# A change to a kernel

A Trainium2 kernel in raw Bass. Each change is traced through the code before it is run; then its result is given, and at the end why.

## The inputs

From the reference program:

~~~python
D_MODEL = 1024
BATCH = 1
SEQ = 128
DEPTH = 2
DEC_BATCH = 1
DEC_SEQ = 128
PAST_LEN = 128
GRID_W = 64
N_LAYERS_A = (DEPTH + 1) // 2
N_LAYERS_B = DEPTH // 2
A_HEADS = 8
A_DQK = 128
A_DV = 256
A_QK = A_HEADS * A_DQK
A_VW = A_HEADS * A_DV
A_IN_COLS = 2 * A_QK + 2 * A_VW + 4 * A_HEADS
A_CONV = 5
A_CHUNK = 64
B_CONV = 31
D_FF = 3584
N_EXPERTS = 8
TOP_K = 2
EPS = 1e-6
POS_THETA = 10000.0
kernel_name = 'hybrid_mlstm_conformer_diffusion_step'
_drawn_inputs = setup_inputs
def setup_inputs(seed: int = 0) -> dict:
    key = jax.random.key(seed)
    ks = jax.random.split(key, 32)
    nrm = lambda k, shape, s: jax.random.normal(k, shape, jnp.float32) * s
    gain = lambda k, shape: 1.0 + nrm(k, shape, 0.02)
    D = D_MODEL
    return {
        'x_prompt': nrm(ks[0], (BATCH, SEQ, D), 1.0),
        'x_sample': nrm(ks[1], (DEC_BATCH, DEC_SEQ, D), 1.0),
        'state_C': nrm(ks[2], (DEC_BATCH, N_LAYERS_A, 2, A_HEADS, A_DQK, A_DV), 0.5),
        'state_n': nrm(ks[3], (DEC_BATCH, N_LAYERS_A, 2, A_HEADS, A_DQK), 0.5),
        'state_m': nrm(ks[4], (DEC_BATCH, N_LAYERS_A, 2, A_HEADS), 1.0),
        'c': nrm(ks[5], (DEC_BATCH, D), 1.0),
        'c_ctx': nrm(ks[6], (D,), 1.0),
        'w_ada': nrm(ks[7], (DEPTH, D, 6 * D), 0.5 * D ** -0.5),
        'b_ada': nrm(ks[8], (DEPTH, 6 * D), 0.02),
        'norm_mix': gain(ks[9], (DEPTH, D)),
        'norm_ffn': gain(ks[10], (DEPTH, D)),
        'a_w_in': nrm(ks[11], (N_LAYERS_A, D, A_IN_COLS), D ** -0.5),
        'a_w_conv': nrm(ks[12], (N_LAYERS_A, A_CONV, 2 * A_QK), A_CONV ** -0.5),
        'a_b_gate': jnp.array([0.0, 3.0, 0.0, 3.0], jnp.float32)[None, :, None]
                    + nrm(ks[13], (N_LAYERS_A, 4, A_HEADS), 0.1),
        'a_gn': gain(ks[14], (N_LAYERS_A, A_VW)),
        'a_w_out': nrm(ks[15], (N_LAYERS_A, A_VW, D), A_VW ** -0.5),
        'b_w_pw1': nrm(ks[16], (N_LAYERS_B, D, 2 * D), D ** -0.5),
        'b_w_dw': nrm(ks[17], (N_LAYERS_B, B_CONV, D), B_CONV ** -0.5),
        'b_b_dw': nrm(ks[18], (N_LAYERS_B, D), 0.02),
        'b_norm': gain(ks[19], (N_LAYERS_B, D)),
        'b_w_pw2': nrm(ks[20], (N_LAYERS_B, D, D), D ** -0.5),
        'ff_w1': nrm(ks[21], (N_LAYERS_A, D, 2 * D_FF), D ** -0.5),
        'ff_w2': nrm(ks[22], (N_LAYERS_A, D_FF, D), D_FF ** -0.5),
        'moe_router': nrm(ks[23], (N_LAYERS_B, D, N_EXPERTS), D ** -0.5),
        'moe_w1': nrm(ks[24], (N_LAYERS_B, N_EXPERTS, D, 2 * D_FF), D ** -0.5),
        'moe_w2': nrm(ks[25], (N_LAYERS_B, N_EXPERTS, D_FF, D), D_FF ** -0.5),
        'norm_out': gain(ks[26], (D,)),
    }
def setup_inputs(seed=0):
    import zlib
    import numpy as np
    out = dict(_drawn_inputs(seed))
    spreads = {}
    factors = {'state_C': 4.525,
     'state_n': 8.0,
     'state_m': 6.698,
     'norm_ffn': 4.118,
     'a_gn': 6.973,
     'b_b_dw': 8.0,
     'b_norm': 6.695,
     'norm_out': 2.791}
    for name, (base, spread) in spreads.items():
        noise = np.random.default_rng([zlib.crc32(name.encode()), seed]).standard_normal(out[name].shape)
        drawn = base * np.exp(spread * noise) if base else spread * noise
        out[name] = __import__('jax').numpy.asarray(drawn.astype(out[name].dtype))
    for name, factor in factors.items():
        out[name] = (out[name] * factor).astype(out[name].dtype)
    return out
~~~

## The kernel

This version passes the check below. Parts that the changes do not touch are left out, as marked.

~~~python
import numpy as np
import concourse.bass as bass
from concourse import mybir
from contextlib import ExitStack
P = 128
D = 1024
KD = D // P
G = 2
T = G * P
HEADS = 8
DV = 256
DVA = DV + 1
DIR = 2
FF = 3584
FC = FF // P
EXPERTS = 8
# ... lines 17 to 20 left out
ROWS = 32 * (DIR - 1) + HEADS
BIG = 1e30
SLOTS = 7
STAGE = 3072
MIX = 2048
ADA_TILES = 4
# ... lines 27 to 67 left out
ST_MOE = ST_PW2 + N_PW2
ROW = 512
GROUPS = FF // ROW
GC = ROW // P
PER = STAGE // ROW
EXPERT_ROWS = []
# ... lines 74 to 82 left out
GATHER_ROW = 156
CUT = 3
CUTS = len(EXPERT_ROWS) // CUT
W_BUFS = 4
FF_CUTS = 2 * FC
FRONT = CUT * ROW // P
def behind(row):
    return min(row // CUT + W_BUFS, CUTS)
# ... lines 91 to 103 left out
C_DESC = C_MASK + DIR * P
C_EPS = C_DESC + G * EXPERTS
C_TRI = C_EPS + 1
C_IOTA = C_TRI + P
# ... lines 108 to 114 stand in the diff
    ALU = mybir.AluOpType
    ACT = mybir.ActivationFunctionType
    X = mybir.AxisListType.X
    ctx = ExitStack()
    with ctx:
        def sb(name, *shape):
            return ctx.enter_context(nc.sbuf_tensor(name, list(shape), f32))
        def sem(name):
            return ctx.enter_context(nc.semaphore(name))
        ring = sb("ring", P, SLOTS, STAGE)
        x = sb("x", P, G, D)
        xn = sb("xn", P, G, D)
        hT = sb("hT", P, KD, T)
        gate_b = sb("gate_b", P, G * D)
        so = sb("so", P, 2 * HEADS, T)
        vec = sb("vec", P, V_ALL)
        cst = sb("cst", P, C_ALL)
        rc = sb("rc", ROWS, 4)
        wg = so[:, :, :].rearrange("p c t -> p (c t)")[:, 0:KD * 2 * ROWS].rearrange("p (k w r) -> p k w r", k=KD, w=2)
        wr = sb("wr", P, KD, EXPERTS)
        silu_c = sb("silu_c", P, KD, 32)
        ce = sb("ce", P, KD * G)
        cd = sb("cd", P, KD * G)
        mod = sb("mod", P, 12, KD, G)
        scl = sb("scl", P, 4, KD, G)
        ss = sb("ss", P, G)
        rstd = sb("rstd", P, G)
        mean = sb("mean", P, G)
        half = sb("half", P, G)
# ... lines 144 to 154 stand in the diff
            n = int(np.prod(shape))
            a = work[0:rows, at[0]:at[0] + n]
            at[0] += n
            assert at[0] <= WORK
            if len(shape) == 1:
                return a
            names = "abcd"[:len(shape)]
            return a.rearrange(f"p ({' '.join(names)}) -> p {' '.join(names)}",
                               **{k: v for k, v in zip(names, shape)})
# ... lines 164 to 167 left out
        row = carve(8, P, rows=ROWS)
        nat = carve(8, P, rows=ROWS)
        col = carve(6, ROWS)
# ... lines 171 to 206 left out
        xi = carve(D)
        y_sb = carve(D)
# ... lines 209 to 213 left out
        sel = carve(G, EXPERTS)
        place = carve(G, EXPERTS)
        spill = carve(G, EXPERTS)
# ... lines 217 to 222 stand in the diff
        gain_out = work[:, 0:D]
        th = carve(ROW)
        sg = carve(ROW)
        hid_tok = carve(ROW)
        more = OVER + 1
# ... lines 228 to 233 stand in the diff
        ones = cst[:, C_ONE:C_ONE + P]
        mask = cst[:, C_MASK:C_MASK + DIR * P].rearrange("p (d t) -> p d t", d=DIR)
        desc = cst[:, C_DESC:C_DESC + G * EXPERTS].rearrange("p (g e) -> p g e", g=G)
        eps = cst[:, C_EPS:C_EPS + 1]
        tri = cst[:, C_TRI:C_TRI + P]
        iota = cst[:, C_IOTA:C_IOTA + P]
        htok = xn
        first.close()
        def part(name, *shape):
            return ctx.enter_context(nc.sbuf_tensor(name, list(shape), f32r))
        w_hi, w_lo = part("w_hi", P, W_BUFS, CUT * ROW), part("w_lo", P, W_BUFS, CUT * ROW)
        hg = part("hg", P, 2, KD, P)
        hg_hi, hg_lo = hg[:, 0, :, :], hg[:, 1, :, :]
        hid = part("hid", P, 4, ROW)
        hid_hi, hid_lo = hid[:, 0:2, :], hid[:, 2:4, :]
        hT_hi = hg[:, :, :, :].rearrange("p a k t -> p (a k t)").rearrange("p (k t) -> p k t", t=T)
        hT_lo = [hid[:, 2:4, :].rearrange("p a (k t) -> p (a k) t", t=T), part("hT_lo", P, KD // 2, T)[:, :, :]]
        og_hi, og_lo = (a.rearrange(n).rearrange("p (s c t) -> p s c t", s=4, c=2)
                        for a, n in ((hg[:, :, :, :], "p a k t -> p (a k t)"), (hid[:, :, :], "p a n -> p (a n)")))
# ... lines 253 to 258 stand in the diff
        no_in = sem("no_in")
        loaded = [sem(f"loaded{i}") for i in range(SLOTS)]
        stage_used = sem("stage_used")
# ... lines 262 to 285 left out
        u_done, e_done, act_done = sem("u_done"), sem("e_done"), sem("act_done")
# ... lines 287 to 292 left out
        sel_ready, pos_psum, plan_ready = sem("sel_ready"), sem("pos_psum"), sem("plan_ready")
        htok_psum, htok_ready0, htok_ready1 = sem("htok_psum"), sem("htok_ready0"), sem("htok_ready1")
        gathered, hg_hi_ready, hg_ready, y_ready = sem("gathered"), sem("hg_hi_ready"), sem("hg_ready"), sem("y_ready")
# ... lines 296 to 301 stand in the diff
        hid_turned, hid_hi_ready, hid_ready = sem("hid_turned"), sem("hid_hi_ready"), sem("hid_ready")
        block = ctx.enter_context(nc.Block())
        def slot(n):
            return n % SLOTS
# ... lines 306 to 317 left out
        def _(sp):
            def load(src, base, count, width, first=0):
                def one(n, row, j):
                    sp.wait_ge(stage_used, n - SLOTS + 1)
                    sp.dma_start(ring[:, slot(base + j), 0:width],
                                 src[bass.ds(row, 1), :, :].rearrange("o p n -> (o p) n")
                                 ).then_inc(loaded[slot(base + j)], 16)
                turns = count // SLOTS
                if turns > 1:
                    with sp.Fori(0, turns) as i:
                        for j in range(SLOTS):
                            one(i * SLOTS + (base + j), i * SLOTS + (first + j), j)
                else:
                    turns = 0
                for j in range(turns * SLOTS, count):
                    one(base + j, first + j, j)
            sp.dma_start(vec[:, :], vecs).then_inc(vec_in, 16)
            for n in range(SLOTS):
                if n == 2:
                    sp.dma_start(x[:, :, :], x_in).then_inc(x_in_s, 16)
                    sp.dma_start(gate[:, 1, :], pos).then_inc(pos_in, 16)
                    sp.dma_start(cst[:, :], consts).then_inc(cst_in, 16)
                sp.dma_start(ring[:, n, 0:MIX], mix[n]).then_inc(loaded[n], 16)
            load(mix, SLOTS, ST_FF - SLOTS, MIX, SLOTS)
            load(ff, ST_FF, FC, STAGE)
            load(mix, ST_PW1, ST_MOE - ST_PW1, MIX, ST_FF)
            def expert_stage(m, row, j):
                sp.dma_start(ring[:, slot(ST_MOE + j), :], moe[bass.ds(row, 1), :, :].rearrange("o p n -> (o p) n")
                             ).then_inc(loaded[slot(ST_MOE + j)], 16)
# ... lines 347 to 365 stand in the diff
            pool.memset(half[:, :], -0.5)
            pool.memset(silu_c[:, :, :], 0.0).then_inc(silu_zero, 1)
            pool.memset(vaug[:, :, :, DV:DVA], 1.0).then_inc(memsets, 1)
# ... lines 369 to 376 left out
            def norm_root(q):
                pool.wait_ge(ss_ready, q + 1)
                pool.wait_ge(ss1_ready, q + 1)
                pool.tensor_scalar(mean[:, :], ss[:, :], EPS, None, ALU.add).then_inc(mean_ready, 1)
                roots[0] += 1
                pool.wait_ge(mean_ready, roots[0])
                pool.tensor_tensor(rstd[:, :], mean[:, :], half[:, :], ALU.pow).then_inc(rstd_ready, 1)
# ... lines 384 to 387 left out
            for it in range(ITS):
                h, g = it // 2, it % 2
                pool.wait_ge(hs_squared, it + 1)
                pool.tensor_scalar(mean[:, 0:1], small[:, 4:5], EPS, None, ALU.add).then_inc(mean_ready, 1)
                roots[0] += 1
                pool.wait_ge(mean_ready, roots[0])
                pool.tensor_tensor(small[:, 6:7], mean[:, 0:1], half[:, 0:1], ALU.pow).then_inc(hs_root, 1)
                if g == 1 and h + 2 < HEADS:
                    pool.wait_ge(num_done, it + 1)
                    state_in(h + 2)
# ... lines 398 to 404 stand in the diff
            pool.memset(pad31, 0.0).then_inc(memsets, 1)
            norm_root(2)
            norm_root(3)
            pool.wait_ge(xg_zeroed, 16 * ZEROED)
# ... lines 409 to 411 left out
            for j in range(2):
                for g in range(G):
                    n = j * G + g
                    pool.indirect_dma_start(xg[:, :], bass.IndirectOffsetOnAxis(ap=dest[:, n:n + 1], axis=0),
                                            htok[:, g, :], None).then_inc(xg_stored, 16)
# ... lines 417 to 427 stand in the diff
                for j in range(2):
                    n = 2 * G + j * G + g
                    pool.indirect_dma_start(picked[:, j, g, :], None, yg[:, :],
                                            bass.IndirectOffsetOnAxis(ap=dest[:, n:n + 1], axis=0)
# ... lines 432 to 434 left out
        def _(act):
            n_chain = [0]
            def link(ins):
                n_chain[0] += 1
                ins.then_inc(act_chain, 1)
                act.wait_ge(act_chain, n_chain[0])
            act.wait_ge(vec_in, 16)
            act.activation(ce[:, :], vec[:, V_COND:V_COND + KD * G], ACT.Exp, scale=-1.0).then_inc(cond_exp, 1)
# ... lines 443 to 451 left out
            def norm_turn(q):
                square_sum(q)
                act.activation(xn[:, 0, :], x[:, 0, :], ACT.Copy, scale=rstd[:, 0:1]).then_inc(xn0_ready, 1)
                turn_out(q)
            def turn_out(q):
                for b in range(2):
# ... lines 458 to 460 left out
                    for i in range(4):
                        k = 4 * b + i
                        act.activation(hT[:, k, 0:P], ps[:, YB + b, i * P:(i + 1) * P], ACT.Identity,
                                       scale=scl[:, q, k, 0:1], bias=mod[:, 3 * q, k, 0:1]).then_inc(hT0_ready, 1)
            def gate_copies(q):
                for i in range(4):
# ... lines 467 to 469 left out
                    act.activation(gate[:, i // 2, (i % 2) * 512:(i % 2 + 1) * 512], ps[:, i, :],
                                   ACT.Copy).then_inc(gateb_ready, 1)
            def ada_evict(w, stage):
                act.wait_ge(stage_used, stage + 1)
                if w >= 1:
                    act.wait_ge(ada_turned, w)
                act.activation(ada_rows, ps[:, MODB, :], ACT.Copy).then_inc(ada_out, 1)
            act.wait_ge(cst_in, 16)
            square_sum(0)
            act.activation(xn[:, 0, :], x[:, 0, :], ACT.Copy, scale=rstd[:, 0:1]).then_inc(xn0_ready, 1)
# ... lines 480 to 482 left out
            act.activation(gate_tok, ps[:, UB + 1, 0:G * 2 * ROWS], ACT.Copy).then_inc(gates_out, 1)
            def qk_out(h):
                act.wait_ge(stage_used, IN_STAGE[3 * h] + 1)
# ... lines 486 to 502 left out
            def qk_tanh(h):
# ... lines 504 to 506 left out
                act.activation(eq[:, h % 2, :, :], ca[:, h % 2, :, :], ACT.Tanh, scale=0.5).then_inc(qk_exp, 1)
            def v_out(h):
                act.wait_ge(stage_used, IN_STAGE[3 * h + 1] + 1)
                act.activation(vaug[:, h % 2, :, 0:DV], ps[:, MISC, :].rearrange("p (g v) -> p g v", g=G), ACT.Copy
                               ).then_inc(proj_out, 1)
            def o_out(h):
                act.wait_ge(stage_used, IN_STAGE[3 * h + 2] + 1)
                act.activation(so[:, 2 * h:2 * h + 2, :], ps[:, MISC, :].rearrange("p (c t) -> p c t", c=2), ACT.Tanh,
                               scale=0.5).then_inc(proj_out, 1)
# ... lines 516 to 536 left out
            act.activation(row[:, 2:4, :], rt[:, 4, :, :], ACT.Exp, scale=-1.0).then_inc(gate_exps, 1)
            act.activation(row[:, 4, :], row[:, 7, :], ACT.Exp, scale=-1.0, bias=rc[:, 2:3]).then_inc(gate_exps, 1)
# ... lines 539 to 541 left out
            for h in range(HEADS):
# ... lines 543 to 547 left out
                act.activation(stc[:, h % 2, :, :], ps[:, QB:QB + 2, 0:DVA], ACT.Copy).then_inc(qc_used, 1)
# ... lines 549 to 571 left out
            act.wait_ge(xg_zeroed, 16 * ZEROED)
# ... lines 573 to 575 left out
            for s in range(N_OUT):
                n = ST_OUT + s
                if s >= 4:
                    act.wait_ge(stage_used, ST_OUT + s - 3)
                act.activation(og_hi[:, s % 4, :, :], so[:, 2 * s:2 * s + 2, :], ACT.Copy).then_inc(og_hi_ready, 1)
                act.wait_ge(loaded[slot(n)], 16 * (n // SLOTS + 1))
                for j in range(2):
                    b = (2 * s + j) % W_BUFS
                    if s >= 2:
                        if j == 0:
                            act.wait_ge(out_used, s - 1)
                        else:
                            act.wait_ge(stage_used, ST_OUT + s - 1)
                    act.activation(w_hi[:, b, 0:D], ring[:, slot(n), j * D:(j + 1) * D], ACT.Copy).then_inc(out_hi, 1)
                if s == 3:
                    gate_copies(0)
            def ff_high(c, j):
                n = ST_FF + c
                act.wait_ge(loaded[slot(n)], 16 * (n // SLOTS + 1))
                if c >= 2:
                    if j == 0:
                        act.wait_ge(front_used, c - 1)
                    else:
                        act.wait_ge(stage_used, ST_FF + c - 1)
                act.activation(w_hi[:, (2 * c + j) % W_BUFS, :], ring[:, slot(n), j * CUT * ROW:(j + 1) * CUT * ROW],
                               ACT.Copy).then_inc(hi_ready, 1)
            act.wait_ge(out_used, N_OUT - 1)
            ff_high(0, 0)
            act.wait_ge(stage_used, ST_OUT + N_OUT - 1)
            ff_high(0, 1)
            norm_turn(1)
            for b in range(2):
# ... lines 608 to 610 left out
                act.activation(hT_hi[:, ks, :], hT[:, ks, :], ACT.Copy).then_inc(hT_hi_ready, 1)
# ... lines 612 to 631 left out
            for s in range(N_PW1):
                act.wait_ge(stage_used, pw1_stage(s) + 1)
                act.activation(fe[:, s % 2, :], ps[:, UB + s % 2, T:2 * T], ACT.Tanh, scale=0.5).then_inc(glu_exp, 1)
# ... lines 635 to 649 left out
            act.activation(rb, rb, ACT.Exp, scale=-0.5).then_inc(rb_ready, 1)
            for k in range(KD):
                act.wait_ge(z_ready, k + 1)
                act.activation(ez[:, k, :], z[:, k, :], ACT.Tanh, scale=0.5).then_inc(ez_ready, 1)
# ... lines 654 to 658 left out
            for b in range(2):
                act.wait_ge(htok_psum, b + 1)
                act.activation(htok[:, 0, b * 512:(b + 1) * 512], ps[:, YB + b, :], ACT.Copy).then_inc(htok_ready0, 1)
            def hg_high(i):
                act.wait_ge(gathered, i + 1)
                act.activation(hg_hi, ps[:, UB:UB + 2, :].rearrange("p b (k t) -> p (b k) t", k=4), ACT.Copy
                               ).then_inc(hg_hi_ready, 1)
            def last_output(i):
                act.wait_ge(stage_used, i * CUTS + ST_MOE)
                act.activation(y_sb.rearrange("p (b n) -> p b n", b=2), ps[:, YB:YB + 2, :], ACT.Copy
                               ).then_inc(y_ready, 1)
                act.wait_ge(y_ready, i + 1)
# ... lines 671 to 680 stand in the diff
                    for q in range(GROUPS):
# ... lines 682 to 691 stand in the diff
                        if s % 2 == 0:
                            act.wait_ge(loaded[sl], i * (16 * FC // SLOTS) + 16 * ((ST_MOE + s // 2) // SLOTS + 1))
# ... lines 694 to 701 stand in the diff
            act.wait_ge(fin_ready, 1)
            act.dma_start(y_out[:, 1, :], xn[:, 1, :]).then_inc(y_stored, 16)
            act.wait_ge(fin_ready, 2)
            act.dma_start(y_out[:, 0, :], xn[:, 0, :]).then_inc(y_stored, 16)
# ... lines 706 to 710 left out
        def _(dve):
            n_chain = [0]
            def link(ins):
                n_chain[0] = n_chain[0] + 1
                ins.then_inc(dve_chain, 1)
                dve.wait_ge(dve_chain, n_chain[0])
            STT, TT, TS = dve.scalar_tensor_tensor, dve.tensor_tensor, dve.tensor_scalar
            dve.wait_ge(cond_exp, 1)
            link(TS(cd[:, :], ce[:, :], 1.0, None, ALU.add))
# ... lines 720 to 725 left out
            TT(x[:, 1, :], x[:, 1, :], gate[:, 1, :], ALU.add).then_inc(x_ready, 1)
            def modulation(w):
# ... lines 728 to 737 left out
                else:
# ... lines 739 to 741 left out
                    STT(scl[:, q, :, :], mod[:, v, :, :], 1.0, vec[:, gain:gain + KD].unsqueeze(2).to_broadcast([P, KD, G]),
                        ALU.add, ALU.mult).then_inc(mod_ready, 1)
            def square_sum(q):
                dve.tensor_tensor_reduce(out=xn[:, 1, :], in0=x[:, 1, :], in1=x[:, 1, :], scale=1.0 / D, scalar=0.0,
                                         op0=ALU.mult, op1=ALU.add, accum_out=ss[:, 1:2]).then_inc(ss1_ready, 1)
                dve.wait_ge(rstd_ready, q + 1)
            def norm(q):
                dve.wait_ge(x_ready, q + 1)
                square_sum(q)
                TS(xn[:, 1, :], x[:, 1, :], rstd[:, 1:2], None, ALU.mult).then_inc(xn1_ready, 1)
            def norm_turn(q):
                if q > 0:
                    norm(q)
                for b in range(2):
# ... lines 756 to 758 left out
                    for i in range(4):
                        k = 4 * b + i
                        TS(hT[:, k, P:T], ps[:, YB + 2 + b, i * P:(i + 1) * P], scl[:, q, k, 1:2], mod[:, 3 * q, k, 1:2],
                           ALU.mult, ALU.add).then_inc(hT1_ready, 1)
# ... lines 763 to 769 left out
            STT(rt[:, 4, :, :], rt[:, 3, :, :], -1.0, rt[:, 3, :, :], ALU.mult, ALU.min).then_inc(gate_abs, 1)
# ... lines 771 to 794 left out
            TT(rt[:, 4, :, :], rt[:, 3, :, :], row[:, 6:8, :], ALU.add).then_inc(gate_M, 1)
# ... lines 796 to 804 left out
            def gate_columns():
# ... lines 806 to 809 left out
                TS(kscale[:, 0, :], kscale[:, 0, :], Q_SCALE, None, ALU.mult).then_inc(cols_ready, 1)
# ... lines 811 to 814 left out
            def masked(it):
                dve.wait_ge(front, it + 1)
                TT(tmp[:, it % 2, :, :], ps[:, UB + it % 2, P:3 * P].rearrange("p (d t) -> p d t", d=DIR), mask,
                   ALU.add).then_inc(tmp_ready, 1)
# ... lines 819 to 845 left out
            def head_sum(it):
# ... lines 847 to 862 left out
                STT(hs, src[:, 1, 0:DV], small[:, 15:16], h0, ALU.mult, ALU.add).then_inc(num_used, 1)
            def head_normed(it):
# ... lines 865 to 867 left out
                TS(hn, hs, small[:, 6:7], None, ALU.mult).then_inc(hn_ready, 1)
# ... lines 869 to 906 left out
            def residual(q, last_stage, scale=1.0):
                dve.wait_ge(stage_used, last_stage)
# ... lines 909 to 913 left out
                TT(x[:, :, :], x[:, :, :], gate, ALU.add).then_inc(x_ready, 1)
            def ff_low(c, j):
                n = 2 * c + j
                dve.wait_ge(hi_ready, n + 1)
                TT(w_lo[:, n % W_BUFS, :], ring[:, slot(ST_FF + c), j * CUT * ROW:(j + 1) * CUT * ROW],
                   w_hi[:, n % W_BUFS, :].bitcast(f32), ALU.subtract).then_inc(split_ready, 1)
# ... lines 920 to 933 left out
            for b in range(2):
                ks = slice(4 * b, 4 * b + 4)
                dve.wait_ge(hT_hi_ready, b + 1)
                TT(hT_lo[b], hT[:, ks, :], hT_hi[:, ks, :].bitcast(f32), ALU.subtract).then_inc(hT_lo_ready, 1)
            for c in range(FC):
                for j in range(2):
                    if c + 1 < FC:
                        ff_low(c + 1, j)
                    if j == 0:
                        dve.wait_ge(e_done, c + 1)
                        up = ps[:, UB + c % 2, T:2 * T]
# ... lines 945 to 947 left out
                        TT(ff_lo[:, c % 2, :], fact[:, c % 2, :], ff_hi[:, c % 2, :].bitcast(f32), ALU.subtract
                           ).then_inc(act_done, 1)
# ... lines 950 to 952 left out
            for s in range(N_PW1):
# ... lines 954 to 984 left out
                dve.wait_ge(dve_chain, n_chain[0])
                TT(out, out, sums[1], ALU.add).then_inc(cv_ready, 1)
# ... lines 987 to 1004 left out
            for j in range(2):
                link(dve.tensor_reduce(tk[:, j, :], cur, X, ALU.max))
                link(TT(key, cur, bc(tk[:, j, :]), ALU.is_equal))
                link(TT(key, key, desc, ALU.mult))
                link(dve.tensor_reduce(tk[:, 4 + j, :], key, X, ALU.max))
                link(TT(oh[:, j, :, :], desc, bc(tk[:, 4 + j, :]), ALU.is_equal))
                if j == 0:
                    link(STT(l2, oh[:, 0, :, :], -3e38, lg, ALU.mult, ALU.add))
                    cur = l2
            TT(sel, oh[:, 0, :, :], oh[:, 1, :, :], ALU.add).then_inc(sel_ready, 1)
            TT(tk[:, 2, :], tk[:, 1, :], tk[:, 0, :], ALU.subtract).then_inc(route_gap, 1)
# ... lines 1016 to 1018 left out
            dve.wait_ge(route_exp, 1)
            link(TS(tk[:, 6, :], tk[:, 3, :], 1.0, None, ALU.add))
            link(dve.reciprocal(tk[:, 7, :], tk[:, 6, :]))
# ... lines 1022 to 1052 stand in the diff
                TT(hg_lo, ps[:, UB:UB + 2, :].rearrange("p b (k t) -> p (b k) t", k=4),
# ... lines 1054 to 1081 stand in the diff
                link(TS(picked[:, 0, g, :], picked[:, 0, g, :], tk[:, 7, g:g + 1], None, ALU.mult))
                link(STT(picked[:, 1, g, :], picked[:, 1, g, :], tk[:, 8, g:g + 1], picked[:, 0, g, :], ALU.mult, ALU.add))
                link(TT(picked[:, 0, g, :], picked[:, 1, g, :], gate[:, g, :], ALU.mult))
                ins = TT(x[:, g, :], x[:, g, :], picked[:, 0, g, :], ALU.add)
# ... lines 1086 to 1090 left out
            STT(xn[:, 1, :], x[:, 1, :], rstd[:, 1:2], no, ALU.mult, ALU.mult).then_inc(fin_ready, 1)
            dve.wait_ge(xn0_ready, 5)
            TT(xn[:, 0, :], xn[:, 0, :], no, ALU.mult).then_inc(fin_ready, 1)
        @block.tensor
        def _(pe):
            def arrived(n, j=None):
                j = n if j is None else j
                sl = slot(j)
# ... lines 1099 to 1102 left out
            def ada(a, n):
# ... lines 1104 to 1110 left out
                ins.then_inc(stage_used, 1)
            def ada_turn(w):
# ... lines 1113 to 1115 left out
                rows = ident.rearrange("p (j r) -> p j r", j=ADA_TILES)[:, :, 0:G]
# ... lines 1117 to 1160 left out
            def project(s):
# ... lines 1162 to 1177 left out
                ins.then_inc(stage_used, 1)
# ... lines 1179 to 1278 left out
            def down(src, base, stages, src_ready=None):
                for s in range(stages):
# ... lines 1281 to 1290 left out
                    ins.then_inc(stage_used, 1)
# ... lines 1292 to 1298 left out
            for s in range(N_OUT):
                pe.wait_ge(og_lo_ready, s + 1)
                for j in range(2):
# ... lines 1302 to 1309 left out
                    ins.then_inc(stage_used if j else out_used, 1)
# ... lines 1311 to 1315 left out
            def up_part(c):
                if c >= 2:
                    pe.wait_ge(act_done, c - 1)
                for j in range(2):
                    for k in range(KD):
                        i, n = divmod(j * KD + k, FRONT)
                        if n == 0:
                            pe.wait_ge(split_ready, 2 * c + i + 1)
# ... lines 1324 to 1330 left out
            def down_part(c):
                b = (2 * c + 1) % W_BUFS
                pe.wait_ge(act_done, c + 1)
# ... lines 1334 to 1339 left out
                ins.then_inc(stage_used, 1)
# ... lines 1341 to 1366 left out
            for s in range(N_PW1):
# ... lines 1368 to 1374 left out
                ins.then_inc(stage_used, 1)
# ... lines 1376 to 1415 left out
            def gather(i):
                pe.wait_ge(xi_in, i * 16 + 16)
                for k in range(KD):
                    ins = pe.transpose(ps[:, UB + k // 4, (k % 4) * P:(k % 4 + 1) * P], xi[:, k * P:(k + 1) * P], ident)
                ins.then_inc(gathered, 1)
            def product(out, hi, lo, w, start, stop):
                w = (slice(None), w[0], slice(w[1], w[1] + ROW))
# ... lines 1423 to 1436 stand in the diff
                            if q == 0:
                                pe.wait_ge(y_ready, i + 1)
# ... lines 1439 to 1447 stand in the diff
                        ins.then_inc(u_done, 1)
                    if r in TURN_ROW:
                        t = TURN_ROW.index(r)
                        pe.wait_ge(act_done, i * GROUPS + (FC + t + 1))
# ... lines 1452 to 1459 stand in the diff
    cst = np.zeros((P, C_ALL), np.float32)
    cst[:, C_ID:C_ID + P] = np.eye(P)
    cst[:, C_ONE:C_ONE + P] = 1.0
# ... lines 1463 to 1472 left out
    quarter = D // 4
    freqs = (np.float32(10000.0) ** (-np.arange(quarter, dtype=np.float32) / quarter)).astype(np.float32)
    ar, ac = r[:, None] * freqs, c[:, None] * freqs
    pos = np.zeros((P, D), np.float32)
    pos[:, :] = np.concatenate([np.sin(ar), np.cos(ar), np.sin(ac), np.cos(ac)], axis=-1)
    return cst, pos
def kernel(**inputs):
# ... lines 1480 to 1488 left out
    consts, pos = _constants()
# ... lines 1490 to 1523 left out
        for r, (kind, q, k, half) in enumerate(EXPERT_ROWS):
# ... lines 1525 to 1544 left out
~~~

## The check

Each version is built for the chip and then run in the instruction-level simulator with its race detector on. The run must end, and the outputs must be finite and agree with the reference within bounds. A version can fail by a data race, a semaphore race, a deadlock, NaN or inf, wrong values, a read of memory that it has not written, or a refusal by the build. The simulator fills memory that was never written with NaN and refuses most reads of bytes that still belong to an earlier tile.

## Change 1, to the kernel above

~~~diff
--- before.py
+++ after.py
@@ -108,7 +108,11 @@
 C_ALL = C_IOTA + P
 OVER = (2 * G * P - 1) // (P + 1)
 ITEMS = EXPERTS + OVER
-ZEROED = ITEMS + 1 + OVER
+SIDE = 64
+SMALL = EXPERTS - 1
+P_ITEMS, P_EXPERT, P_BIG, P_LOADS, P_ALL = 0, 1, SMALL + OVER, SMALL + OVER + 1, SMALL + OVER + 2
+YG_ZERO = SMALL + 2
+ZEROED = ITEMS + 1 + ITEMS + 2 - YG_ZERO
 def mlstm_conformer_kernel(nc, vecs, consts, rowc, x_in, pos, w_gate, w_router, mix, ff, moe, c0, norm_out,
                            y_out, c_out, m_out):
     f32 = mybir.dt.float32
@@ -144,11 +148,11 @@
         small = sb("small", P, 16)
         f32r = mybir.dt.float32r
         first = ExitStack()
-        plan_f = sb("plan_f", P, 8)
-        plan = ctx.enter_context(nc.sbuf_tensor("plan", [1, 8], mybir.dt.int32))
+        plan_f = sb("plan_f", P, P_ALL)
+        plan = ctx.enter_context(nc.sbuf_tensor("plan", [1, P_ALL], mybir.dt.int32))
         dest = ctx.enter_context(nc.sbuf_tensor("dest", [P, 2 * 2 * G], mybir.dt.uint32))
         xg = nc.dram_tensor("xg", [(ITEMS + 1) * P, D], f32)
-        yg = nc.dram_tensor("yg", [(ITEMS + 1) * P, D], f32)
+        yg = nc.dram_tensor("yg", [(ITEMS + 2) * P, D], f32)
         work = first.enter_context(nc.sbuf_tensor("work", [P, WORK], f32))
         at = [0]
         def carve(*shape, rows=P):
@@ -217,6 +221,10 @@
         chosen = carve(2, G, EXPERTS)
         at_row = carve(2, G)
         over = carve(4, EXPERTS)
+        ranks = carve(7, EXPERTS)
+        one_of = carve(4)
+        side_x = carve(KD, SIDE)
+        side_th, side_sg, side_tok = carve(ROW // 2), carve(ROW // 2), carve(ROW // 2)
         assert at[0] <= 2 * HEADS * T
         at[0] = 0
         work = hT[:, :, :].rearrange("p k t -> p (k t)")
@@ -228,6 +236,8 @@
         hit = carve(more, EXPERTS)
         hit_desc = carve(more, EXPERTS)
         has, who = carve(more), carve(more)
+        side_y = xn[:, 0, 0:ROW]
+        side_hid = xn[:, 0, ROW:2 * ROW].rearrange("p (q c h t) -> p q c h t", q=2, c=2, h=2)
         picked = ring[:, 0:2, 0:G * D].rearrange("p j (g n) -> p j g n", g=G)
         gate = gate_b[:, 0:G * D].rearrange("p (g d) -> p g d", g=G)
         ident = cst[:, C_ID:C_ID + P]
@@ -253,6 +263,7 @@
         ff_hi, ff_lo = (hid[:, _n, :].rearrange("p (c t) -> p c t", t=T) for _n in range(2))
         ps = ctx.enter_context(nc.psum_tensor("ps", [P, 8, 512], f32))
         MODB, MISC, UB, YB, QB = 0, 1, 2, 4, 6
+        BIG_UP, SIDE_UP, SIDE_Y = 1, 3, 7
         TAPB = 5
         ADA_AT_COL = 480
         vec_in, cst_in, x_in_s, pos_in, late_in = sem("vec_in"), sem("cst_in"), sem("x_in_s"), sem("pos_in"), sem("late_in")
@@ -296,6 +307,10 @@
         zeros_ready, xg_zeroed, dest_ready, xg_stored = (sem("zeros_ready"), sem("xg_zeroed"), sem("dest_ready"),
                                                          sem("xg_stored"))
         all_stored = sem("all_stored")
+        side_in, side_turned, side_x_ready = sem("side_in"), sem("side_turned"), sem("side_x_ready")
+        side_tanh, side_chain, side_done = sem("side_tanh"), sem("side_chain"), sem("side_done")
+        side_hid_turned, side_hid_ready = sem("side_hid_turned"), sem("side_hid_ready")
+        side_y_ready, side_y_stored = sem("side_y_ready"), sem("side_y_stored")
         xi_in, yg_stored, picked_in = sem("xi_in"), sem("yg_stored"), [sem("picked_in0"), sem("picked_in1")]
         hi_ready, split_ready, front_used = sem("hi_ready"), sem("split_ready"), sem("front_used")
         hT_hi_ready, hT_lo_ready = sem("hT_hi_ready"), sem("hT_lo_ready")
@@ -347,19 +362,32 @@
             for m in range(SLOTS):
                 sp.wait_ge(stage_used, ST_MOE + m - SLOTS + 1)
                 expert_stage(m, m, m)
-            with sp.Fori(1, (EXPERTS - 1) * FC // SLOTS) as i:
+            with sp.Fori(1, FC // SLOTS) as i:
                 for j in range(SLOTS):
                     sp.wait_ge(split_ready, i * (2 * SLOTS) + (FF_CUTS + 2 * (j - SLOTS + 1)))
                     expert_stage(i * SLOTS + j, i * SLOTS + j, j)
             sp.wait_ge(plan_ready, 1)
-            items = sp.value_load(plan[0:1, 7:8], min_val=1, max_val=1 + OVER)
-            with sp.Fori(0, items) as k:
-                e = sp.value_load(plan[0:1, bass.ds(k + 1, 1)], min_val=0, max_val=EXPERTS - 1)
+            loads = sp.value_load(plan[0:1, P_LOADS:P_LOADS + 1], min_val=SMALL - 1, max_val=SMALL - 1 + OVER)
+            with sp.Fori(0, loads) as k:
+                e = sp.value_load(plan[0:1, bass.ds(k + P_EXPERT, 1)], min_val=0, max_val=EXPERTS - 1)
                 with sp.Fori(0, FC // SLOTS) as i:
                     for j in range(SLOTS):
-                        sp.wait_ge(split_ready, k * CUTS + i * (2 * SLOTS)
-                                   + (FF_CUTS + (EXPERTS - 1) * CUTS + 2 * (j - SLOTS + 1)))
+                        sp.wait_ge(split_ready, k * CUTS + i * (2 * SLOTS) + (FF_CUTS + CUTS + 2 * (j - SLOTS + 1)))
                         expert_stage(None, e * FC + i * SLOTS + j, j)
+            big = sp.value_load(plan[0:1, P_BIG:P_BIG + 1], min_val=1, max_val=EXPERTS - 1)
+            for j in range(SLOTS):
+                sp.wait_ge(split_ready, loads * CUTS + (FF_CUTS + CUTS + 2 * (j - SLOTS + 1)))
+                expert_stage(None, big * FC + j, j)
+            with sp.Fori(1, FC // SLOTS) as i:
+                for j in range(SLOTS):
+                    sp.wait_ge(stage_used, loads * CUTS + i * (2 * SLOTS) + (ST_MOE + CUTS + 2 * (j - SLOTS + 1)))
+                    expert_stage(None, big * FC + i * SLOTS + j, j)
+            rows = sp.snap((loads + 3) * P)
+            sp.wait_ge(side_y_ready, 1)
+            for n in range(2):
+                sp.dma_start(yg[bass.ds(rows, SIDE), :].rearrange("t (h s n) -> t h s n", h=2, s=2)[:, :, n, :],
+                             side_y[n * SIDE:(n + 1) * SIDE, :].rearrange("t (h n) -> t h n", h=2)
+                             ).then_inc(side_y_stored, 16)
         @block.gpsimd
         def _(pool):
             pool.memset(zeros, 0.0).then_inc(zeros_ready, 1)
@@ -398,7 +426,7 @@
                 if it < ITEMS + 1:
                     pool.dma_start(xg[it * P:(it + 1) * P, :], zeros).then_inc(xg_zeroed, 16)
                 elif it < ZEROED:
-                    i = it - OVER
+                    i = it - ITEMS - 1 + YG_ZERO
                     pool.dma_start(yg[i * P:(i + 1) * P, :], zeros).then_inc(xg_zeroed, 16)
             norm_root(1)
             pool.wait_ge(x_ready, 3)
@@ -417,11 +445,14 @@
             pool.wait_ge(xg_stored, 64)
             pool.dma_start(xi, xg[0:P, :]).then_inc(xi_in, 16)
             pool.wait_ge(plan_ready, 1)
-            items = pool.value_load(plan[0:1, 0:1], min_val=EXPERTS, max_val=ITEMS)
+            items = pool.value_load(plan[0:1, P_ITEMS:P_ITEMS + 1], min_val=SMALL, max_val=SMALL + OVER)
             with pool.Fori(0, items) as i:
                 pool.wait_ge(gathered, i + 1)
                 pool.dma_start(xi, xg[bass.ds((i + 1) * P, P), :]).then_inc(xi_in, 16)
-            pool.wait_ge(yg_stored, items * 16 + 16)
+            pool.wait_ge(gathered, items + 1)
+            pool.dma_start(xi[0:SIDE, :], xg[bass.ds((items + 1) * P, SIDE), :]).then_inc(side_in, 16)
+            pool.wait_ge(yg_stored, items * 16 + 32)
+            pool.wait_ge(side_y_stored, 32)
             pool.tensor_tensor(mean[:, :], half[:, :], half[:, :], ALU.add).then_inc(all_stored, 1)
             pool.wait_ge(all_stored, 1)
             for g in range(G):
@@ -671,10 +702,14 @@
                 act.dma_start(yg[bass.ds(i * P, P), :], y_sb).then_inc(yg_stored, 16)
             hg_high(0)
             act.wait_ge(plan_ready, 1)
-            items = act.value_load(plan[0:1, 0:1], min_val=EXPERTS, max_val=ITEMS)
-            with act.Fori(0, items) as i:
+            items = act.value_load(plan[0:1, P_ITEMS:P_ITEMS + 1], min_val=SMALL, max_val=SMALL + OVER)
+            def expert(i, big):
                 for s in range(CUTS + 1):
                     if s == W_BUFS:
+                        if big:
+                            act.wait_ge(side_turned, 1)
+                            act.activation(side_x, ps[:, SIDE_UP, :].rearrange("p (k t) -> p k t", t=SIDE), ACT.Copy
+                                           ).then_inc(side_x_ready, 1)
                         last_output(i)
                     if s == STORED_CUT:
                         act.wait_ge(yg_stored, i * 16 + 16)
@@ -682,10 +717,17 @@
                         if s == behind(UP_END[q]):
                             act.wait_ge(u_done, i * GROUPS + (FC + q + 1))
                             act.activation(th, ps[:, 2 * (q % 2), :], ACT.Tanh, scale=0.5).then_inc(e_done, 1)
+                            if big:
+                                act.activation(side_th, ps[:, SIDE_UP, 0:ROW // 2], ACT.Tanh, scale=0.5
+                                               ).then_inc(side_tanh, 1)
                         if s == behind(TURN_ROW[q]):
                             act.wait_ge(hid_turned, i * GROUPS + (q + 1))
                             act.activation(hid_hi[:, q % 2, :], ps[:, 6, :], ACT.Copy).then_inc(hid_hi_ready, 1)
-                    if s == behind(GATHER_ROW):
+                            if big:
+                                act.wait_ge(side_hid_turned, q + 1)
+                                act.activation(side_hid[:, q % 2, :, :, :].rearrange("p c h t -> p (c h t)"),
+                                               ps[:, BIG_UP, 0:ROW // 2], ACT.Copy).then_inc(side_hid_ready, 1)
+                    if s == behind(GATHER_ROW) and not big:
                         hg_high(i + 1)
                     if s < CUTS:
                         sl = slot(ST_MOE + s // 2)
@@ -694,8 +736,11 @@
                         act.wait_ge(stage_used, i * CUTS + (ST_MOE + s - W_BUFS + 1))
                         act.activation(w_hi[:, s % W_BUFS, :], ring[:, sl, s % 2 * CUT * ROW:(s % 2 + 1) * CUT * ROW],
                                        ACT.Copy).then_inc(hi_ready, 1)
-            last_output(items)
-            act.wait_ge(act_done, items * GROUPS + FC)
+            with act.Fori(0, items) as i:
+                expert(i, False)
+            expert(items, True)
+            last_output(items + 1)
+            act.wait_ge(act_done, items * GROUPS + (FC + GROUPS))
             act.dma_start(gain_out, norm_out).then_inc(no_in, 16)
             square_sum(4)
             act.activation(xn[:, 0, :], x[:, 0, :], ACT.Copy, scale=rstd[:, 0:1]).then_inc(xn0_ready, 1)
@@ -1022,31 +1067,53 @@
             link(TT(tk[:, 8, :], tk[:, 7, :], tk[:, 3, :], ALU.mult))
             dve.wait_ge(pos_psum, 1)
             count, is_over, rank, order = (over[:, n, :] for n in range(4))
+            key8, big, cap, slots, base, jump, moved = (ranks[:, n, :] for n in range(7))
+            top, big_desc, items = one_of[:, 0:1], one_of[:, 1:2], one_of[:, 2:3]
+            desc0, number = desc[:, 0, :], iota[:, 0:EXPERTS]
+            def row_bc(a):
+                return a.unsqueeze(1).to_broadcast([P, G, EXPERTS])
             link(dve.tensor_copy(count, ps[:, MISC, G * EXPERTS:(G + 1) * EXPERTS]))
-            link(TS(is_over, count, float(P), None, ALU.is_gt))
+            link(STT(key8, count, float(EXPERTS), desc0, ALU.mult, ALU.add))
+            link(dve.tensor_reduce(top, key8[:, 1:EXPERTS], X, ALU.max))
+            link(TT(big, key8, top.to_broadcast([P, EXPERTS]), ALU.is_equal))
+            link(TS(cap, big, float(SIDE), float(P), ALU.mult, ALU.add))
+            link(TT(is_over, count, cap, ALU.is_gt))
+            TT(moved, big, desc0, ALU.mult)
+            dve.tensor_copy(slots, number)
             link(dve.tensor_tensor_scan(rank, cst[:, C_ONE:C_ONE + EXPERTS], is_over, 0.0, ALU.mult, ALU.add))
+            dve.tensor_reduce(big_desc, moved, X, ALU.add)
+            TS(items, rank[:, EXPERTS - 1:EXPERTS], float(SMALL), None, ALU.add)
             link(TT(order, is_over, rank, ALU.mult))
+            link(TS(slots[:, SMALL:EXPERTS], big_desc, -1.0, float(EXPERTS), ALU.mult, ALU.add))
+            link(STT(moved, slots, -1.0, items.to_broadcast([P, EXPERTS]), ALU.mult, ALU.add))
+            link(TT(moved, moved, big, ALU.mult))
+            link(TT(slots, slots, moved, ALU.add))
+            TS(base, slots, float(P), None, ALU.mult)
+            link(STT(jump, order, float(P), cap, ALU.mult, ALU.subtract))
+            link(TT(jump, jump, base, ALU.subtract))
             pos = ps[:, MISC, 0:G * EXPERTS].rearrange("p (g e) -> p g e", g=G)
-            link(STT(spill, order.unsqueeze(1).to_broadcast([P, G, EXPERTS]), -2.0, desc, ALU.add, ALU.add))
-            link(STT(spill, pos, float(P), spill, ALU.is_ge, ALU.mult))
-            link(TT(spill, spill, desc, ALU.subtract))
-            link(STT(place, spill, float(P), pos, ALU.mult, ALU.add))
+            TS(jump, jump, float((SMALL - 1) * P), None, ALU.add)
+            link(TT(spill, pos, row_bc(cap), ALU.is_ge))
+            link(TT(spill, spill, row_bc(jump), ALU.mult))
+            link(TT(spill, spill, row_bc(base), ALU.add))
+            link(TT(place, spill, pos, ALU.add))
             link(TT(chosen, oh, place.unsqueeze(1).to_broadcast([P, 2, G, EXPERTS]), ALU.mult))
             link(dve.tensor_reduce(at_row, chosen, X, ALU.add))
             for n in range(2):
                 ins = TS(dest[:, n * 2 * G:(n + 1) * 2 * G], at_row.rearrange("p j g -> p (j g)"),
-                         float((EXPERTS + n) * P), None, ALU.add)
+                         float(n * P), None, ALU.add)
             ins.then_inc(dest_ready, 1)
             link(TT(hit, order.unsqueeze(1).to_broadcast([P, more, EXPERTS]),
                     iota[:, 1:1 + more].unsqueeze(2).to_broadcast([P, more, EXPERTS]), ALU.is_equal))
             link(TT(hit_desc, hit, desc[:, 0, :].unsqueeze(1).to_broadcast([P, more, EXPERTS]), ALU.mult))
             dve.tensor_reduce(has, hit, X, ALU.add)
             link(dve.tensor_reduce(who, hit_desc, X, ALU.add))
-            STT(plan_f[:, 2:2 + OVER], has[:, 0:OVER], float(EXPERTS), who[:, 0:OVER], ALU.mult, ALU.subtract)
-            dve.memset(plan_f[:, 1:2], float(EXPERTS - 1))
-            dve.memset(plan_f[:, 5:7], 0.0)
-            link(TS(plan_f[:, 0:1], rank[:, EXPERTS - 1:EXPERTS], float(EXPERTS), None, ALU.add))
-            link(TS(plan_f[:, 7:8], rank[:, EXPERTS - 1:EXPERTS], 1.0, None, ALU.add))
+            STT(plan_f[:, SMALL:SMALL + OVER], has[:, 0:OVER], float(EXPERTS), who[:, 0:OVER], ALU.mult, ALU.subtract)
+            link(STT(plan_f[:, P_EXPERT:SMALL], desc0[:, 1:SMALL], -1.0, big[:, 1:SMALL], ALU.add, ALU.mult))
+            TT(plan_f[:, P_EXPERT:SMALL], plan_f[:, P_EXPERT:SMALL], number[:, 1:SMALL], ALU.add)
+            dve.tensor_copy(plan_f[:, P_ITEMS:P_ITEMS + 1], items)
+            TS(plan_f[:, P_BIG:P_BIG + 1], big_desc, -1.0, float(EXPERTS), ALU.mult, ALU.add)
+            link(TS(plan_f[:, P_LOADS:P_LOADS + 1], items, -1.0, None, ALU.add))
             dve.tensor_copy(plan[0:1, :], plan_f[0:1, :]).then_inc(plan_ready, 1)
             def hg_low(i):
                 dve.wait_ge(hg_hi_ready, i + 1)
@@ -1054,28 +1121,41 @@
                    hg_hi.bitcast(f32), ALU.subtract).then_inc(hg_ready, 1)
             hg_low(0)
             dve.wait_ge(plan_ready, 1)
-            items = dve.value_load(plan[0:1, 0:1], min_val=EXPERTS, max_val=ITEMS)
+            items = dve.value_load(plan[0:1, P_ITEMS:P_ITEMS + 1], min_val=SMALL, max_val=SMALL + OVER)
             start = n_chain[0]
-            with dve.Fori(0, items) as i:
+            def expert(i, big):
                 for s in range(CUTS + 1):
                     for q in range(GROUPS):
                         b = 2 * (q % 2)
+                        up = BIG_UP if big else b + 1
                         if s == behind(UP_END[q]):
                             dve.wait_ge(e_done, i * GROUPS + (FC + q + 1))
                             n_chain[0] = i * GROUPS + (start + q)
                             link(STT(sg, th, 1.0, ps[:, b, :], ALU.add, ALU.mult))
-                            STT(hid_tok, sg, 0.5, ps[:, b + 1, :], ALU.mult, ALU.mult).then_inc(act_done, 1)
+                            STT(hid_tok, sg, 0.5, ps[:, up, :], ALU.mult, ALU.mult).then_inc(act_done, 1)
+                            if big:
+                                n = ROW // 2
+                                dve.wait_ge(side_tanh, q + 1)
+                                STT(side_sg, side_th, 1.0, ps[:, SIDE_UP, 0:n], ALU.add, ALU.mult).then_inc(side_chain, 1)
+                                dve.wait_ge(side_chain, q + 1)
+                                STT(side_tok, side_sg, 0.5, ps[:, SIDE_UP, n:2 * n], ALU.mult, ALU.mult
+                                    ).then_inc(side_done, 1)
                         if s == behind(TURN_ROW[q]):
                             dve.wait_ge(hid_hi_ready, i * GROUPS + (q + 1))
                             TT(hid_lo[:, q % 2, :], ps[:, 6, :], hid_hi[:, q % 2, :].bitcast(f32), ALU.subtract
                                ).then_inc(hid_ready, 1)
-                    if s == behind(GATHER_ROW):
+                    if s == behind(GATHER_ROW) and not big:
                         hg_low(i + 1)
                     if s < CUTS:
                         dve.wait_ge(hi_ready, i * CUTS + (FF_CUTS + s + 1))
                         TT(w_lo[:, s % W_BUFS, :], ring[:, slot(ST_MOE + s // 2), s % 2 * CUT * ROW:(s % 2 + 1) * CUT * ROW],
                            w_hi[:, s % W_BUFS, :].bitcast(f32), ALU.subtract).then_inc(split_ready, 1)
-            n_chain[0] = items * GROUPS + start
+            with dve.Fori(0, items) as i:
+                expert(i, False)
+            expert(items, True)
+            dve.wait_ge(stage_used, items * CUTS + (ST_MOE + CUTS))
+            dve.tensor_copy(side_y, ps[:, SIDE_Y, :]).then_inc(side_y_ready, 1)
+            n_chain[0] = items * GROUPS + (start + GROUPS)
             dve.wait_ge(gateb_ready, 16)
             for g in range(G):
                 dve.wait_ge(picked_in[g], 32)
@@ -1423,14 +1503,21 @@
                 return three(out, hi, lo, w_hi[w], w_lo[w], start, stop)
             gather(0)
             pe.wait_ge(plan_ready, 1)
-            items = pe.value_load(plan[0:1, 0:1], min_val=EXPERTS, max_val=ITEMS)
-            with pe.Fori(0, items) as i:
+            items = pe.value_load(plan[0:1, P_ITEMS:P_ITEMS + 1], min_val=SMALL, max_val=SMALL + OVER)
+            def side(bank, col, tokens_64, w, start, stop):
+                n = ROW // 2
+                for h in range(2):
+                    ins = pe.matmul(ps[h * SIDE:(h + 1) * SIDE, bank, col * n:(col + 1) * n], tokens_64, w[:, h * n:(h + 1) * n],
+                                    start=start, stop=stop)
+                return ins
+            def expert(i, big):
                 pe.wait_ge(hg_ready, i + 1)
                 for r, (kind, q, k, half) in enumerate(EXPERT_ROWS):
                     s = r // CUT
                     if r % CUT == 0:
                         pe.wait_ge(split_ready, i * CUTS + (FF_CUTS + s + 1))
                     w = (s % W_BUFS, (r % CUT) * ROW)
+                    raw = ring[:, slot(ST_MOE + r // PER), r % PER * ROW:(r % PER + 1) * ROW]
                     if kind == "down":
                         if (k, half) == (0, 0):
                             pe.wait_ge(hid_ready, i * GROUPS + (q + 1))
@@ -1439,9 +1526,24 @@
                         c = slice(k * P, (k + 1) * P)
                         ins = product(ps[:, YB + half, :], hid_hi[:, q % 2, c], hid_lo[:, q % 2, c], w,
                                       (q, k) == (0, 0), (q, k) == (GROUPS - 1, GC - 1))
+                        if big:
+                            if (k, half) == (0, 0):
+                                pe.wait_ge(side_hid_ready, q + 1)
+                            ins = side(SIDE_Y, half, side_hid[:, q % 2, k % 2, k // 2, :], raw, (q, k, half) == (0, 0, 0),
+                                       (q, k, half) == (GROUPS - 1, GC - 1, 1))
                     else:
-                        ins = product(ps[:, 2 * (q % 2) + (kind == "up"), :], hg_hi[:, k, :], hg_lo[:, k, :], w,
-                                      k == 0, k == KD - 1)
+                        up = kind == "up"
+                        if big and up and k == 0 and q >= 1:
+                            pe.wait_ge(side_hid_ready, q)
+                        bank = BIG_UP if big and up else 2 * (q % 2) + up
+                        ins = product(ps[:, bank, :], hg_hi[:, k, :], hg_lo[:, k, :], w, k == 0, k == KD - 1)
+                        if big:
+                            if not up and k == 0:
+                                if q == 0:
+                                    pe.wait_ge(side_x_ready, 1)
+                                else:
+                                    pe.wait_ge(side_done, q)
+                            ins = side(SIDE_UP, int(up), side_x[:, k, :], raw, k == 0, k == KD - 1)
                     if r % CUT == CUT - 1:
                         ins.then_inc(stage_used, 1)
                     if r in UP_END:
@@ -1452,8 +1554,21 @@
                         for c in range(GC):
                             ins = pe.transpose(ps[:, 6, c * P:(c + 1) * P], hid_tok[:, c * P:(c + 1) * P], ident)
                         ins.then_inc(hid_turned, 1)
-                    if r == GATHER_ROW:
+                        if big:
+                            pe.wait_ge(side_done, t + 1)
+                            for c in range(2):
+                                ins = pe.transpose(ps[:, BIG_UP, c * P:(c + 1) * P], side_tok[:, c * P:(c + 1) * P], ident)
+                            ins.then_inc(side_hid_turned, 1)
+                    if r == GATHER_ROW and not big:
                         gather(i + 1)
+            with pe.Fori(0, items) as i:
+                expert(i, False)
+            pe.wait_ge(side_in, 16)
+            for k in range(KD):
+                ins = pe.transpose(ps[:, SIDE_UP, k * SIDE:(k + 1) * SIDE], xi[0:SIDE, k * P:(k + 1) * P],
+                                   ident[0:SIDE, 0:SIDE])
+            ins.then_inc(side_turned, 1)
+            expert(items, True)
 _INPUTS = ("vecs", "consts", "rowc", "x_in", "pos", "w_gate", "w_router", "mix", "ff", "moe", "c0", "norm_out")
 _OUTPUTS = (("y_out", (P, G, D)), ("c_out", (HEADS, P, DIR, DVA)), ("m_out", (ROWS, 1)))
 def _constants():
~~~

### Trace

1. Hunks in order.
- Constants: OVER = 511//129 = 3, ITEMS 11, SIDE 64, SMALL 7, P_BIG 10, P_LOADS 11, P_ALL 12, YG_ZERO 9, ZEROED = 12+13-9 = 16.
- `plan` grows to 12 columns, `yg` to 13 blocks.
- New carves `ranks`, `one_of`, `side_x`, `side_th/sg/tok`; `side_y` and `side_hid` alias `xn[:, 0, :]`.
- Banks BIG_UP 1, SIDE_UP 3, SIDE_Y 7; eleven `side_*` semaphores.
- SP: expert 0 static, `loads` experts, then `big`, then two `side_y` stores.
- Pool: zero blocks remapped, 64-row `xi` load, new final waits.
- ACT, DVE and PE: loop body becomes `expert(i, big)`, one extra big trip; DVE routing rewritten.
- PE: `side()` matmuls, side transposes.

2. Carve space. The growth is 56+4+512+768 = 1340 floats against `2 * HEADS * T` = 4096. `xi` and `y_sb` take 2048; the printed small carves add 16·3+32+4+32 = 116, giving 3504. Lines 209 to 213 are left out, so the total cannot be closed.

3. Zeroing. Trips it = 0..11 fill `xg` blocks 0..11; it = 12..15 give i = 9..12 of `yg`. The header of this loop is left out; `ITS` pairs 8 heads with 2 groups, so 16 trips, equal to ZEROED = 16, and the wait `16 * ZEROED` = 256 is reachable. `yg` blocks 0..items+1 (at least 0..8) come from `last_output`; 9..12 are zeroed. The side store goes to block loads+3 = items+2, at most 12, inside 13 blocks.

4. Routing on DVE. Does an unlinked instruction feed its neighbour? `TT(moved)` and `tensor_copy(slots)` are followed by the linked scan, then `tensor_reduce(big_desc, moved)`. `big_desc` and `items` are followed by linked `order`; `base` by linked `jump`; `TS(jump, jump, ...)` by linked `spill`. In each case a linked instruction sits between writer and reader. One write-after-write remains: `STT(moved, slots, ...)` overwrites `moved` after two links behind the reduce that read it.
 Arithmetic, taking desc = 8−e as the removed lines imply: key8 = 8·count + desc is unique, `big` is one-hot in 1..7, slots[7] = index of big, slots[big] = items. With big = 7 slot 7 becomes items. An overflow token lands at pos − cap + (order+6)·128, block 7 for order 1. A big token with pos 128..191 lands in block items+1, which Pool loads as the side rows. `plan_f[1:7]` = e + big·(7−e), so the big expert's slot holds expert 7. Columns 0, 1..6, 7..9, 10, 11 are all written before the copy.

5. SP counts. FC = 28 stages per expert, CUTS = 56. Static trips i = 1..3 finish expert 0. Trip k = 0, i = 0, j = 0 waits split_ready ≥ 56+56−12 = 100, cuts 0..43 of item 0, which frees stage 21 for stage 28 in the same slot. The big expert's first seven stages use the same form with k = loads. Its later stages wait on `stage_used`, since PE now reads `raw` from the ring: i = 1, j = 0 needs loads·56+56+14−12 = items·56+2, stage 0 consumed, then stage 7 loads. PE puts `stage_used` on the last side matmul, so the ring read is covered. The `picked` gathers into ring slots 0..1 follow `side_y_stored`, which follows the final `stage_used`.

6. Side input. Pool waits gathered ≥ items+1; PE gathers 0..items, so this is met, and `xi` is then free. Bank 3 in the last normal item: groups q odd use bank 3, last q = 5, and `gather(items)` writes banks 2..3, read by `hg_high` and `hg_low`. The side transposes into `ps[:, SIDE_UP]` come after only `pe.wait_ge(side_in, 16)`; `pe.wait_ge(hg_ready, items+1)` stands at the head of `expert(items, True)`, after them. Is the read of bank 3 by `hg_low(items)` ordered before? It is issued at s = behind(156) = min(52+4, 56) = 56, the last step of the DVE trip, after the `hid_lo` instructions of that step. PE's waits after row 156 are split_ready up to cut 55 (issued at s = 55) and hid_ready for q = 6. Both come before `hg_low` in DVE program order, unless the left-out layout of EXPERT_ROWS says otherwise; even at s = 56 the `for q` block precedes `hg_low`. On ACT likewise `hg_high(i+1)` at s = 56 follows `hid_hi`. `side_in` derives only from `gathered`. So the chain from `hg_high`/`hg_low` reading banks 2..3 to PE's transposes into bank 3 has no semaphore: `hg_ready` is waited on too late. This is a write-after-read race on PSUM bank 3.

7. Timing of that race. After gather at row 156, PE runs eleven more rows and needs hid_ready for q = 6. If TURN_ROW[6] ≥ 156, `hid_hi` is at s = 56, directly before `hg_high`; PE still has several product rows to run while ACT and DVE read the bank, so the values probably survive in time. No increment after those reads reaches PE before the transposes, so the ordering is absent on every schedule. In the passing code the next PE write to banks 2..3 came after `hg_ready`, at the head of the trip.

8. Accumulation in bank 3. For each q, the gate matmuls at k = 0 use start=True on columns 0..255, and the up matmuls at k = 0 use start=True on columns 256..511 in the same quadrants. The Trainium skill, PSUM — Partial Sum Buffer, states that such a start clears the written-bits of the whole bank on those quadrants, so a group still open there would overwrite. If gate and up rows alternate by k, the sums are wrong; if the eight gate rows finish first, only bits are cleared and data stays. EXPERT_ROWS is left out. In bank 7 only (0,0,0) starts, once per partition half; half = 1 then overwrites on clear bits in disjoint columns, the idiom that page allows.

9. Readers of bank 3 in the big trip. ACT's `side_th` follows u_done, attached to the last side matmul; DVE waits side_tanh, and PE's next gate waits side_done ≥ q. `side_x` copy: ACT waits side_turned, PE waits side_x_ready before q = 0; ACT reaches s = 4 without needing big-trip stage_used beyond items·56+ST_MOE, since its copy stands before the s = 4 weight wait. No cycle arises.

10. Bank 1. Up matmuls for q wait side_hid_ready ≥ q, after the transposes of t = q−1 and ACT's copy. ACT issues that copy at behind(TURN_ROW[q−1]); whether TURN_ROW[q−1] precedes the first up row of q lies in left-out lines. If it did not, PE would wait on its own later transposes. `side_hid` aliases `htok`, whose scatter completed (xg_stored 64) before `xi` was first loaded.

11. Final counts. `last_output` runs items+2 times, matching yg_stored ≥ items·16+32; act_done ends at FC+(items+1)·7, matching the wait; `n_chain` is advanced by the same GROUPS.

12. Weighing. The unordered write to bank 3 against `hg_high(items)` and `hg_low(items)` follows from printed lines and occurs before the big trip begins, so it ranks ahead of the possible deadlock of step 10 and the possible wrong sums of step 8, both of which depend on unseen rows. A build refusal over carve space cannot be excluded. The forecast is a data race on PSUM bank 3.

Verdict before the run: it fails with a data race (chance of passing: 14 in 100).

### Result

The version failed with a data race.

~~~text
PsumBankConflict: PSUM bank conflict (core 0): PE WRITE(ps) and the earlier Activation READ(ps) both use PSUM bank 3, partitions 0-31, and nothing orders them: the earlier instruction is Activation instruction #907 and engine PE is only synchronized with Activation instructions through #906.
Prior Instruction I-2051 : ACT Activation wait:S[gathered]>=R[Activation_tmp_2048] out=[dt.float32r@hg_set:[[2048, 128], [1, 1024]]] in=[dt.float32@ps_set+1024:[[4096, 128], [1, 1024]], 0, 1, 0] func=ActivationFunctionType.Copy  update:S[hg_hi_ready]++1
Current Instruction I-9130 :  PE Matmult wait:S[side_in]>=16 out=[dt.float32@ps_set+1536:[[4096, 128], [1, 64]]] in=[dt.float32@cst_set:[[785, 64], [1, 64]], dt.float32@so_set:[[4096, 64], [1, 128]]] start_tensor_calc=True stop_tensor_calc=True is_transpose=True tile_size=(64, 128) tile_position=(0, 0) 
~~~

## Trying a fix

Step 6: PE I-9130, waiting only `side_in` >= 16, writes bank 3 (offset 1536), while Activation I-2051 (#907, `hg_high(i + 1)`) reads banks 2 and 3. PE knows Activation through #906. A wait on `hg_ready` before the transposes covers this read and DVE's `hg_low`.

~~~diff
--- before.py
+++ after.py
@@ -1564,4 +1564,5 @@
             with pe.Fori(0, items) as i:
                 expert(i, False)
+            pe.wait_ge(hg_ready, items + 1)
             pe.wait_ge(side_in, 16)
             for k in range(KD):
~~~

`hg_low(items)` raises `hg_ready` to `items + 1` after both reads of bank 3, and it needs only `gather(items)`, which stands earlier on PE, so the new wait adds no cycle. The risks left are hidden ones: two starting groups share bank 3 if gate and up rows alternate, and the wait on `side_hid_ready` depends on where `TURN_ROW` lies. These rest on left-out lines, yet a pass is more likely than not. Chance of passing: 66 in 100.

The patched version passed the check.

The run confirms that one wait on `hg_ready` closes the race, and that nothing hidden behind it fails in the simulator; the patched version was not run on a chip. It cures the fault and gives up no part of the change. The forecast's "it needs only `gather(items)`" is false: `hg_low` also has `dve.wait_ge(hg_hi_ready, i + 1)`, and both reads stand behind earlier ACT and DVE work.

## Why change 1 failed

The Trainium skill, PSUM — Partial Sum Buffer, gives the rule: accesses of two engines to one bank and quadrant need a semaphore between them. Before the change, `pe.wait_ge(hg_ready, i + 1)` at the head of each trip ordered the reads of the gathered rows before the next PE write to banks 2 and 3. The new side transposes write bank 3 ahead of that wait.

On a chip (not run), an overlap would, by that page, raise a collision error and corrupt reads, and a late read would take side tokens into `hg`.

The trace in hindsight. Step 6 decided it.

False: step 1, "eleven `side_*` semaphores"; there are ten. Step 5, "needs loads·56+56+14−12 = items·56+2"; the wait is for ST_MOE + items·56 + 2. Step 3, "The header of this loop is left out"; the header `for it in range(ITS):` is printed, and only the value of `ITS` is left out. Step 4 names a write-after-write, but the pair it describes, the overwrite of `moved` after the reduce that read it, is a write-after-read.

Step 7's "values probably survive in time" was a guess on left-out rows and was not tested. Steps 2, 3, 8 and 10 rested in part on left-out lines. The build accepted the carve space. The patched version keeps the bank 3 `start` flags and the `side_hid_ready` wait that steps 8 and 10 doubted, and in the simulator it gave neither wrong sums nor a deadlock.

To carry over. When new TensorE writes are placed between a loop and a peeled last trip, list which other engines last use that PSUM bank in the same quadrants, and check that a wait, or a chain of waits, orders their completion before the write. A wait for the input DMA does not cover it unless that DMA is itself ordered after those uses, and a wait at the head of the next trip comes too late.
